# A change to a kernel

A Trainium2 kernel in Tile. Each change is traced through the code before it is run; then its result is given, and at the end why.

## The inputs

From the reference program:

~~~python
D_MODEL = 1024
BATCH = 1
SEQ = 2048
DEPTH = 1
CHUNK = 64
N_MIXERS = 4
N_HEADS = 16
HEAD_DIM = D_MODEL // N_HEADS
SB_BLOCK = 128
GMLP_BLOCK = 128
GMLP_WIDTH = 2 * D_MODEL
GMLP_GROUPS = 8
CONV_WIDTH = 3
BAND_CHUNKS = 8
REL_CLIP = 128
D_FF = -(-8 * D_MODEL // (3 * 256)) * 256
EPS = 1e-6
kernel_name = "hybrid_chunk_causal_trunk"
_drawn_inputs = setup_inputs
def setup_inputs(seed: int = 0) -> dict:
    key = jax.random.key(seed)
    ks = jax.random.split(key, 21)
    na, nb, ncv, nd = (_n_layers_of(m) for m in range(N_MIXERS))
    D = D_MODEL
    nrm = lambda k, shape: jax.random.normal(k, shape, jnp.float32)
    return {
        "x": nrm(ks[0], (BATCH, SEQ, D)),
        "c": nrm(ks[1], (BATCH, D)),
        "ada_w": _dense(ks[2], (DEPTH, D, 6 * D), D, 0.5),
        "ada_b": 0.02 * nrm(ks[3], (DEPTH, 6 * D)),
        "norm_g": 1.0 + 0.1 * nrm(ks[4], (DEPTH, 4, D)),
        "ffn_w_in": _dense(ks[5], (DEPTH, D, 2 * D_FF), D),
        "ffn_w_out": _dense(ks[6], (DEPTH, D_FF, D), D_FF),
        "sb_w_qkv": _dense(ks[7], (na, D, 3 * D), D),
        "sb_w_o": _dense(ks[8], (na, D, D), D),
        "sg_w_in": _dense(ks[9], (nb, D, 2 * GMLP_WIDTH), D),
        "sg_ln_g": 1.0 + 0.1 * nrm(ks[10], (nb, GMLP_WIDTH)),
        "sg_w_s": _dense(ks[11], (nb, GMLP_GROUPS, GMLP_BLOCK, GMLP_BLOCK), GMLP_BLOCK),
        "sg_bias": 1.0 + 0.1 * nrm(ks[12], (nb, GMLP_GROUPS, GMLP_BLOCK)),
        "sg_w_out": _dense(ks[13], (nb, GMLP_WIDTH, D), GMLP_WIDTH),
        "sc_w_in": _dense(ks[14], (ncv, D, 3 * D), D),
        "sc_conv_w": _dense(ks[15], (ncv, CONV_WIDTH, D), CONV_WIDTH),
        "sc_w_out": _dense(ks[16], (ncv, D, D), D),
        "cb_w_qkv": _dense(ks[17], (nd, D, 3 * D), D),
        "cb_rel_bias": 0.5 * nrm(ks[18], (nd, N_HEADS, 2 * REL_CLIP + 1)),
        "cb_w_o": _dense(ks[19], (nd, D, D), D),
    }
def setup_inputs(seed=0):
    import zlib
    import numpy as np
    out = dict(_drawn_inputs(seed))
    spreads = {}
    factors = {}
    for name, (base, spread) in spreads.items():
        noise = np.random.default_rng([zlib.crc32(name.encode()), seed]).standard_normal(out[name].shape)
        drawn = base * np.exp(spread * noise) if base else spread * noise
        out[name] = __import__('jax').numpy.asarray(drawn.astype(out[name].dtype))
    for name, factor in factors.items():
        out[name] = (out[name] * factor).astype(out[name].dtype)
    return out
~~~

## The kernel

This version passes the check below. Parts that the changes do not touch are left out, as marked.

~~~python
# ... lines 1 to 4 stand in the diff
from concourse.masks import make_identity
from concourse._compat import with_exitstack
F32 = mybir.dt.float32
F32R = mybir.dt.float32r
AF = mybir.ActivationFunctionType
ALU = mybir.AluOpType
PSUM = bass.MemoryType.PSUM
DRAM = bass.MemoryType.DRAM
P = 128
D = 1024
S = 2048
KC = D // P
NH = 16
HD = 64
NPAIR = NH // 2
BT = 512
NB = S // BT
FF = 2816
FC = FF // P
# ... lines 24 to 27 left out
RATE = (NPAIR * NB - AHEAD) / (NPAIR * (48 + 32 * DIAG_WEIGHT) - 24 - 8 * DIAG_WEIGHT)
VGAP = 2
BUFS = {
    "ht": 5, "whl": 4, "qt": 3, "kt": 7, "v": 7, "aT": 4, "qkn": 2, "wraw": 2,
    "tmp": 4, "w": 3, "a": 10,
}
ORDER_IN_SLOT = [
# ... lines 35 to 41 left out
def f32(ap):
    return ap.bitcast(F32)
@with_exitstack
def hybrid_trunk_kernel(
# ... lines 46 to 55 left out
    win: bass.AP,
    wout: bass.AP,
    out: bass.AP,
):
    nc = tc.nc
    const = ctx.enter_context(tc.tile_pool(name="const", bufs=1))
    dram = ctx.enter_context(tc.tile_pool(name="dram", bufs=1, space=DRAM))
# ... lines 63 to 68 left out
    mhalf = const.tile([P, 1], F32, name="mhalf")
    nc.vector.memset(mhalf, -0.5)
    g_eff = const.tile([P, 2, KC], F32, name="g_eff")
    shift = const.tile([P, 2, KC], F32, name="shift")
    c_act = const.tile([P, KC], F32, name="c_act")
    b_cols = const.tile([P, 4, KC], F32, name="b_cols")
    gc = const.tile([P, 2, KC], F32, name="gc")
    gate_rows = dram.tile([2, P, D], F32, name="gate_rows")
# ... lines 77 to 83 stand in the diff
        ms = pool.tile([P, 1], F32, name=f"{tag}_ms", tag="rms_ms", bufs=4)
        nc.vector.tensor_scalar(ms, ssq, 1.0 / D, EPS, op0=ALU.mult, op1=ALU.add)
# ... lines 86 to 95 stand in the diff
    ops = ctx.enter_context(tc.tile_pool(name="ops", bufs=2, space=PSUM))
    pps = ctx.enter_context(tc.tile_pool(name="pps", bufs=2, space=PSUM))
    ctx.enter_context(
        tc.manual_schedule(
            engines={nc.tensor.engine, nc.scalar.engine, nc.vector.engine, nc.gpsimd.engine}
        )
    )
    weights, keys, values, queries = {}, {}, {}, {}
    raws = {}
    def load_weights(p, t):
        raw = att.tile([P, KC, P], F32, name=f"wr{p}_{t}", tag="wraw", bufs=BUFS["wraw"])
        nc.sync.dma_start(raw, wqkv[p, t])
        raws[p, t] = raw
    def split_weights(p, t):
        raw = raws.pop((p, t))
        hl = att.tile([P, 2, KC, P], F32R, name=f"w{p}_{t}", tag="whl", bufs=BUFS["whl"])
        nc.scalar.copy(hl[:, 0], raw)
        nc.gpsimd.tensor_tensor(hl[:, 1], raw, f32(hl[:, 0]), op=ALU.subtract)
        weights[p, t] = hl
    def ada_load(seg, half, k0, n, tag, bufs):
        w = att.tile([P, n, BT], F32, name=f"aw{seg}_{half}_{k0}", tag=tag, bufs=bufs)
        nc.sync.dma_start(w, ada_w[seg, half, :, k0 : k0 + n])
        return w
    def ada_add(acc, w, k0, i, first):
        k = k0 + i
        scale = c_act[:, k : k + 1]
        if first:
            nc.vector.tensor_scalar(acc, w[:, i], scale, None, op0=ALU.mult)
        else:
            nc.vector.scalar_tensor_tensor(acc, w[:, i], scale, acc, op0=ALU.mult, op1=ALU.add)
    def ada_cols(sums, ps, half):
        for j in range(4):
            k = half * 4 + j
            for n, acc in enumerate(sums):
                nc.tensor.matmul(
                    ps[:, k : k + 1], acc[:, j * P : (j + 1) * P], ones[:, 0:1],
                    start=n == 0, stop=n == len(sums) - 1,
                )
    def ada_done(seg, ps, which, ks=slice(0, KC)):
        if seg % 3 == 0:
            nc.vector.tensor_tensor(
                shift[:, which, ks], ps, b_cols[:, 2 * which, ks], op=ALU.add
            )
            return
        sc = att.tile([P, KC], F32, name=f"sc{which}_{ks.start}", tag="sc", bufs=1)[:, ks]
        nc.vector.tensor_tensor(sc, ps, b_cols[:, 2 * which + 1, ks], op=ALU.add)
        nc.vector.scalar_tensor_tensor(
            g_eff[:, which, ks], sc, 1.0, gc[:, which, ks], op0=ALU.add, op1=ALU.mult
        )
    def late_modulation(segs, tag, n, ahead, waits, pool, ptag):
        chunks = [(seg, half, k0) for seg in segs for half in range(2) for k0 in range(0, KC, n)]
        loaded = []
        def load():
            if len(loaded) < len(chunks):
                loaded.append(ada_load(*chunks[len(loaded)], n, tag, BUFS[tag]))
        for _ in range(ahead):
            load()
        for at, (seg, half, k0) in enumerate(chunks):
            if ahead == 0 or at == 0:
                if ahead == 0:
                    load()
                for _ in range(waits):
                    yield
            if k0 == 0:
                acc = att.tile([P, BT], F32, name=f"aacc{seg}_{half}", tag="tmp", bufs=BUFS["tmp"])
            for i in range(n):
                ada_add(acc, loaded[at], k0, i, k0 + i == 0)
                yield
            if ahead:
                load()
            if k0 + n < KC:
                continue
            for _ in range(3):
                yield
            ps = pool.tile([P, BT], F32, name=f"ap{seg}_{half}", tag=ptag)
            if seg in (2, 5):
                g = seg // 3
                rows = att.tile([P, 2, BT], F32, name=f"gr{g}_{half}", tag="wraw", bufs=BUFS["wraw"])
                nc.sync.dma_start(rows, gate_consts[g : g + 1, half].to_broadcast((P, 2, BT)))
                nc.tensor.matmul(ps, ones, acc, start=True, stop=True)
                for _ in range(3):
                    yield
                nc.vector.tensor_tensor(rows[:, 0], ps, rows[:, 0], op=ALU.add)
                nc.vector.tensor_tensor(rows[:, 0], rows[:, 0], rows[:, 1], op=ALU.mult)
                nc.sync.dma_start(gate_rows[g, :, half * BT : (half + 1) * BT], rows[:, 0])
            else:
                ada_cols([acc], ps, half)
                yield
                sl = slice(4 * half, 4 * half + 4)
                ada_done(seg, ps[:, sl], 1, sl)
            yield
    x_tiles, x_norm, x_rstd = {}, {}, {}
    def x_load(b):
        for i in range(4):
            r0 = b * BT + i * P
            xt = att.tile([P, D], F32, name=f"x{b}_{i}", tag="v", bufs=BUFS["v"])
            nc.sync.dma_start(xt, x[r0 : r0 + P])
            x_tiles[b, i] = xt
    def x_square(b, i):
        xn = att.tile([P, D], F32, name=f"xn{b}_{i}", tag="kt", bufs=BUFS["kt"])
        x_norm[b, i] = xn
        x_rstd[b, i] = rms_scale(att, x_tiles[b, i], f"n0_{b}_{i}", junk=xn)
    def x_scale(b, i):
        nc.vector.tensor_scalar(
            x_norm[b, i], x_tiles.pop((b, i)), x_rstd.pop((b, i)), None, op0=ALU.mult
        )
    def x_turn(b, k):
        pt = tps.tile([P, BT], F32, name=f"xT{b}_{k}", tag="t")
        for i in range(4):
            nc.tensor.transpose(
                pt[:, i * P : (i + 1) * P], x_norm[b, i][:, k * P : (k + 1) * P], ident
            )
        return pt
    def modulate(hl, pt, which, k, name, how="aap"):
        full = att.tile([P, BT], F32, name=name, tag="tmp", bufs=BUFS["tmp"])
        gain, add = g_eff[:, which, k : k + 1], shift[:, which, k : k + 1]
        if how[0] == "a":
            nc.scalar.activation(full, pt, AF.Identity, bias=add, scale=gain)
        else:
            nc.vector.tensor_scalar(full, pt, gain, add, op0=ALU.mult, op1=ALU.add)
        if how[1] == "a":
            nc.scalar.copy(hl[:, 0], full)
        else:
            nc.vector.tensor_copy(hl[:, 0], full)
        eng = nc.gpsimd if how[2] == "p" else nc.vector
        eng.tensor_tensor(hl[:, 1], full, f32(hl[:, 0]), op=ALU.subtract)
    def h_load(p, b):
        h = []
        for k2 in range(KC // 2):
            ht = att.tile([P, 2, 2, BT], F32R, name=f"ht{p}_{b}_{k2}", tag="ht", bufs=BUFS["ht"])
            nc.sync.dma_start(f32(ht), h_s[b][:, 2 * k2 : 2 * k2 + 2])
            h += [ht[:, 0], ht[:, 1]]
        return h
    def project(p, b):
        h = h_load(p, b) if p > 0 else []
        begun = (p, b) == (0, 0)
        def first_norm(k):
            if k >= KC or begun:
                return
            if k % 2 == 0:
                ht = att.tile([P, 2, 2, BT], F32R, name=f"ht{p}_{b}_{k // 2}", tag="ht", bufs=BUFS["ht"])
                h.extend([ht[:, 0], ht[:, 1]])
                tiles.append(ht)
            modulate(h[k], x_turn(b, k), 0, k, f"hf{b}_{k}", HOW[b])
            if k % 2 == 1:
                nc.sync.dma_start(h_s[b][:, k - 1 : k + 1], f32(tiles[-1]))
        tiles = []
# ... lines 243 to 245 left out
        def product(t):
            w = weights[p, t]
            if begun:
                acc = first_acc[t]
            else:
                acc = pps.tile([P, BT], F32, name=f"pj{p}_{b}_{t}", tag="pj")
            ahead = b == NB - 1 and p + 1 < NPAIR
            for k in range(KC):
                if p == 0 and t == 1:
                    first_norm(k + 2)
                    if k == 0 and 0 < b < NB - 1:
                        x_load(b + 1)
                if p == 0 and t == 0 and 0 < b < NB - 1 and k >= 4:
                    x_square(b + 1, k - 4)
                if p == 0 and t == 2 and 0 < b < NB - 1 and k < 4:
                    x_scale(b + 1, k)
                if ahead and k == 0:
                    load_weights(p + 1, t)
                if ahead and k == 6:
                    split_weights(p + 1, t)
                if not begun:
                    mm3(acc, (w[:, 0, k], w[:, 1, k]), (h[k][:, 0], h[k][:, 1]), k == 0, k == KC - 1)
# ... lines 268 to 270 left out
            hl = att.tile([P, 2, BT], F32R, name=f"{tag}n{p}_{b}", tag="qkn", bufs=BUFS["qkn"])
# ... lines 272 to 275 left out
        kt = att.tile([P, 2, BT], F32R, name=f"kt{p}_{b}", tag="kt", bufs=BUFS["kt"])
# ... lines 277 to 283 left out
        qt = att.tile([P, 2, 2, BT], F32R, name=f"qt{p}_{b}", tag="qt", bufs=BUFS["qt"])
# ... lines 285 to 290 left out
        acc = yield from product(2)
        vT = att.tile([P, BT], F32, name=f"vT{p}_{b}", tag="tmp", bufs=BUFS["tmp"])
        nc.scalar.copy(vT, acc)
        for _ in range(VGAP):
            yield
        pt = pps.tile([P, 4, 2, HD], F32, name=f"vt{p}_{b}", tag="pj")
# ... lines 297 to 311 left out
    slices = 3 * KC + VGAP
# ... lines 313 to 331 left out
        for part in range(2):
# ... lines 333 to 351 left out
    def break_sticks(i, r):
        p, e, qb, sc = units[i]
        left, rest, a, n = sticks.pop((i, r))
# ... lines 355 to 372 left out
    def turn(i, j):
        p, e, qb, sc = units[i]
        rb0 = j if sc == qb else 0
        pt = tps.tile([P, BT], F32, name=f"t{i}_{j}", tag="t")
# ... lines 377 to 381 left out
    def split_high(i, j):
        p, e, qb, sc = units[i]
        t0 = j * P if sc == qb else 0
        pt = turned[i, j]
        if i >= whole_from:
            full = att.tile([P, BT], F32, name=f"aT{i}_{j}", tag="aT", bufs=BUFS["aT"])
# ... lines 388 to 391 left out
        hl = att.tile([P, 2, BT], F32R, name=f"aT{i}_{j}", tag="aT", bufs=BUFS["aT"])
        nc.scalar.copy(hl[:, 0, t0:], pt[:, t0:])
        halves[i, j] = hl, t0
    def split_low(i, j):
        if i >= whole_from:
            return
        hl, t0 = halves[i, j]
        pt = turned.pop((i, j))
# ... lines 400 to 402 left out
    def weigh_values(i, j):
        p, e, qb, sc = units[i]
        hl, t0 = halves.pop((i, j))
        if sc == qb and j == 0:
            accs[p, e, qb] = ops.tile([P, BT], F32, name=f"o{p}_{e}_{qb}", tag="o")
        acc = accs[p, e, qb]
        lhs = values[p, sc][:, j, e].rearrange("p a d -> p (a d)")
        if i >= whole_from:
            parts = [(f32(lhs), hl[:, t0:])]
        else:
            parts = [(lhs, hl[:, part, t0:]) for part in range(2)]
        for part, (vals, moving) in enumerate(parts):
            nc.tensor.matmul(
                acc[:, t0:], vals, moving,
                start=sc == qb and j == 0 and part == 0,
                stop=sc == 0 and j == 3 and part == len(parts) - 1,
            )
        if sc == 0 and j == 3:
            o = att.tile([P, BT], F32, name=f"os{p}_{e}_{qb}", tag="tmp", bufs=BUFS["tmp"])
            nc.scalar.copy(o, acc)
            for part in range(2):
                nc.sync.dma_start(
                    o_s[qb][part, p, e * HD : (e + 1) * HD], o[part * HD : (part + 1) * HD]
# ... lines 426 to 429 left out
    nc.scalar.activation(c_act, c_act, AF.Silu)
# ... lines 431 to 440 left out
    for k in range(KC):
        pt = x_turn(0, k)
        xT = att.tile([P, BT], F32, name=f"xTs{k}", tag="a", bufs=BUFS["a"])
        nc.scalar.copy(xT, pt)
        turned_x.append(xT)
    first_acc = {
        1: pps.tile([P, BT], F32, name="pj0_0_1", tag="pj"),
        0: pps.tile([P, BT], F32, name="pj0_0_0", tag="pj"),
        2: ops.tile([P, BT], F32, name="pj0_0_2", tag="o"),
    }
    first_h, stores = [], []
    for half in range(2):
        ks = slice(4 * half, 4 * half + 4)
        sums = {}
        for seg in (0, 1):
            sums[seg] = [
                att.tile([P, BT], F32, name=f"aacc{seg}_{half}_{o}", tag=tag, bufs=BUFS[tag])
                for o, tag in enumerate(("w", "a") if seg else ("w", "w"))
            ]
            for k0 in range(0, KC, 4):
                tag = "ht" if (half, seg, k0) == (1, 1, 4) else "qt"
                w = ada_load(seg, half, k0, 4, tag, BUFS[tag])
                for i in range(4):
                    ada_add(sums[seg][i % 2], w, k0, i, k0 + i < 2)
        for seg in (0, 1):
            ps = zps.tile([P, BT], F32, name=f"acol{seg}_{half}", tag="z")
            ada_cols(sums[seg], ps, half)
            ada_done(seg, ps[:, ks], 0, ks)
# ... lines 469 to 473 left out
        for k in range(4 * half, 4 * half + 4):
            if k % 2 == 0:
                ht = att.tile([P, 2, 2, BT], F32R, name=f"ht0_0_{k // 2}", tag="ht", bufs=BUFS["ht"])
                first_h += [ht[:, 0], ht[:, 1]]
            modulate(first_h[k], turned_x[k], 0, k, f"hf0_{k}", FIRST_HOW[half])
            if k % 2 == 1:
                stores.append((h_s[0][:, k - 1 : k + 1], f32(ht)))
# ... lines 481 to 486 left out
                x_scale(1, i)
        for k in range(4 * half, 4 * half + 4):
            for t in (1, 0, 2):
                w = weights[0, t]
                mm3(
                    first_acc[t], (w[:, 0, k], w[:, 1, k]),
                    (first_h[k][:, 0], first_h[k][:, 1]), k == 0, k == KC - 1,
# ... lines 494 to 502 stand in the diff
        now += 1
        for steps_left in list(beside):
            if next(steps_left, True):
                beside.remove(steps_left)
        while True:
            due = sorted(t for t in tasks if t[0] <= now)
            if not due:
                break
            tasks.remove(due[0])
            due[0][2](*due[0][3])
    banks = {"x": [(pps, "pj"), (pps, "pj"), (zps, "z"), (zps, "z")],
             "y": [(tps, "t"), (tps, "t"), (ops, "o"), (ops, "o")]}
    def bank(side, i, name):
        pool, tag = banks[side][i]
        return pool.tile([P, BT], F32, name=name, tag=tag)
    HALVES = [slice(0, BT), slice(BT, D)]
    def mean_square(ssq, tag):
        ms = att.tile([P, 1], F32, name=f"{tag}_ms", tag="rms_ms", bufs=4)
        nc.vector.tensor_scalar(ms, ssq[0], 1.0 / D, EPS, op0=ALU.mult, op1=ALU.add)
        ms2 = att.tile([P, 1], F32, name=f"{tag}_ms2", tag="rms_ms2", bufs=4)
        nc.vector.scalar_tensor_tensor(ms2, ssq[1], 1.0 / D, ms, op0=ALU.mult, op1=ALU.add)
# ... lines 524 to 526 left out
    def sum_squares(src, tag):
        junk = att.tile([P, BT], F32, name=f"{tag}_junk", tag="tmp", bufs=BUFS["tmp"])
        ssq = att.tile([P, 1], F32, name=f"{tag}_ssq", tag="rms_ssq", bufs=10)
        nc.scalar.activation(junk, src, AF.Square, accum_out=ssq)
        return ssq
    x1_tiles, x1_norm, y_ps, y_gated, y_ssq, y_rstd = {}, {}, {}, {}, {}, {}
    def x1_load(b, i):
        r0 = b * BT + i * P
        xt = att.tile([P, D], F32, name=f"xr{b}_{i}", tag="aT", bufs=BUFS["aT"])
        nc.sync.dma_start(xt, x[r0 : r0 + P])
        x1_tiles[b, i] = xt
    def y_square(b, i, half):
        acc = y_ps.pop((b, i, half))
        y_ssq[b, i, half] = sum_squares(acc, f"y{b}_{i}_{half}")
        t = att.tile([P, BT], F32, name=f"yt{b}_{i}_{half}", tag="a", bufs=BUFS["a"])
        nc.vector.tensor_tensor(t, acc, gate[half], op=ALU.mult)
        y_gated[b, i, half] = t
    def y_norm(b, i):
        y_rstd[b, i] = mean_square([y_ssq.pop((b, i, h)) for h in range(2)], f"y{b}_{i}")
    def x1_add(b, i):
        rstd, x1 = y_rstd.pop((b, i)), x1_tiles[b, i]
        for half, sl in enumerate(HALVES):
            nc.vector.scalar_tensor_tensor(
                x1[:, sl], y_gated.pop((b, i, half)), rstd, x1[:, sl], op0=ALU.mult, op1=ALU.add
            )
        r0 = b * BT + i * P
        nc.sync.dma_start(x1_s[r0 : r0 + P], x1)
    def x1_square(b, i):
        ssq = [sum_squares(x1_tiles[b, i][:, sl], f"x1{b}_{i}_{h}") for h, sl in enumerate(HALVES)]
        y_rstd[b, i] = mean_square(ssq, f"x1{b}_{i}")
    def x1_scale(b, i):
        rstd, x1 = y_rstd.pop((b, i)), x1_tiles.pop((b, i))
        for half, sl in enumerate(HALVES):
# ... lines 560 to 571 stand in the diff
            c0 = (k % 4) * P
# ... lines 573 to 586 stand in the diff
        nc.sync.dma_start(parts, o_s[b][:, k].rearrange("a p t -> p a t"))
        o_parts[b, k] = parts
    O_TAGS = [["kt"] * 3 + ["v"] * 3 + ["qkn"] * 2, ["kt"] * 4 + ["v"] * 4]
    def o_add(b, k):
        parts = o_parts.pop((b, k))
        o = att.tile([P, BT], F32, name=f"of{b}_{k}", tag="tmp", bufs=BUFS["tmp"])
        nc.vector.tensor_tensor(o, parts[:, 0], parts[:, 1], op=ALU.add)
        o_sum[b, k] = o
    def o_prep(b, k):
        o = o_sum.pop((b, k))
        tag = O_TAGS[b % 2][k]
        hl = att.tile([P, 2, BT], F32R, name=f"ohl{b}_{k}", tag=tag, bufs=BUFS[tag])
        nc.scalar.copy(hl[:, 0], o)
        nc.gpsimd.tensor_tensor(hl[:, 1], o, f32(hl[:, 0]), op=ALU.subtract)
        o_split[b, k] = hl
    w_o, wo_raw = {}, {}
    def wo_load(k):
        raw = att.tile([P, D], F32, name=f"wor{k}", tag="wraw", bufs=BUFS["wraw"])
        nc.sync.dma_start(raw, wo[k])
        wo_raw[k] = raw
    def wo_split(k):
        raw = wo_raw.pop(k)
        tag = "ht" if k < 5 else "whl"
        hl = att.tile([P, 2, D], F32R, name=f"wo{k}", tag=tag, bufs=BUFS[tag])
        nc.vector.tensor_copy(hl[:, 0], raw)
        nc.gpsimd.tensor_tensor(hl[:, 1], raw, f32(hl[:, 0]), op=ALU.subtract)
# ... lines 613 to 633 left out
    last = max(d for _, d in ORDER_IN_SLOT)
    weight = 0.0
    ahead_of_wo = lead_in()
    for s in range(4 * len(units) + last):
        if s % 4 == 0 and s // 4 < len(units):
            p, e, qb, sc = units[s // 4]
            project_to(slices * (steps.index((p, qb)) + 1) + 1)
        if s >= LATE_FROM and s % LATE_STEP == 0:
            next(late, None)
        if done == slices * len(steps) and s % WO_STEP == 0:
            next(ahead_of_wo, None)
        for stage, delay in ORDER_IN_SLOT:
            if stage == "proj":
                i = min(s // 4, len(units) - 1)
                weight += DIAG_WEIGHT if units[i][2] == units[i][3] else 1.0
                project_to(slices * AHEAD + weight * RATE * slices)
            elif 0 <= s - delay < 4 * len(units):
                stages[stage](*divmod(s - delay, 4))
    gate = []
    for half, sl in enumerate(HALVES):
        gate.append(att.tile([P, BT], F32, name=f"gate0_{half}", tag="w", bufs=BUFS["w"]))
        nc.sync.dma_start(gate[half], gate_rows[0, :, sl])
# ... lines 656 to 681 stand in the diff
        raw = raw_out.pop((b, half, g))
        hl = att.tile([P, 2, 2, BT], F32R, name=f"w2{b}_{half}_{g}", tag="ht", bufs=BUFS["ht"])
# ... lines 684 to 694 stand in the diff
                y_ps[b, i, half] = bank("x", 2 * (i % 2) + half, f"y{b}_{i}_{half}")
                for k in range(KC):
                    ts = slice(i * P, (i + 1) * P)
                    mm3(
                        y_ps[b, i, half], (o_split[b, k][:, 0, ts], o_split[b, k][:, 1, ts]),
                        (w_o[k][:, 0, sl], w_o[k][:, 1, sl]), k == 0, k == KC - 1,
                    )
                    tick()
                    n = 16 * i + 8 * half + k
                    if b + 1 < NB and n % 4 == 0 and n < 48:
                        if n // 4 < KC:
                            o_load(b + 1, n // 4)
                        if 2 <= n // 4 < KC + 2:
                            o_add(b + 1, n // 4 - 2)
                        if 3 <= n // 4 < KC + 3:
# ... lines 710 to 719 stand in the diff
            after(10, x1_square, b, i)
# ... lines 721 to 741 stand in the diff
        y = att.tile([P, BT], F32, name=f"ys{b}_{i}_{half}", tag="a", bufs=BUFS["a"])
        nc.vector.tensor_tensor(y, acc, gate2[half], op=ALU.mult)
        ys[b, i, half] = y
    def y2_norm(b, i):
# ... lines 746 to 752 stand in the diff
        rstd, t = end_rstd.pop((b, i)), x1_end.pop((b, i))
        for half, sl in enumerate(HALVES):
            y = ys.pop((b, i, half))
            nc.vector.scalar_tensor_tensor(
                t[:, sl], y, rstd, t[:, sl], op0=ALU.mult, op1=ALU.add
            )
# ... lines 759 to 766 stand in the diff
        ts = slice(i * P, (i + 1) * P)
# ... lines 768 to 818 stand in the diff
                for f in (2 * g, 2 * g + 1):
                    for i in range(4):
                        add_out(b, half, f, i)
                    if f % 2 == 0:
# ... lines 823 to 835 stand in the diff
                        add_out(b, half, f, i)
                    after(1, y2_take, b, half, i)
                    after(1, y2_norm, b, i)
                    after(3, finish_tokens, b, i)
                continue
            for i in range(4):
                after(1 + i, y2_take, b, half, i)
# ... lines 843 to 849 stand in the diff
    import numpy as np
    import concourse.bacc as bacc
    from concourse.bass_utils import run_bass_kernel_spmd as run
    get = lambda n: np.asarray(inputs[n])
    cols = lambda a: a.reshape(-1, KC, P).transpose(2, 0, 1)
    bias = get("ada_b")[0].reshape(6, D)
    gains = get("norm_g")[0]
    laid = {
# ... lines 858 to 860 left out
        "ada_b_cols": cols(bias[[0, 1, 3, 4]]),
        "g_cols": cols(gains[[0, 2]]),
        "gate_consts": np.stack([bias[[2, 5]], gains[[1, 3]]]).reshape(2, 2, 2, BT).transpose(1, 2, 0, 3),
        "wqkv": get("sb_w_qkv")[0].reshape(KC, P, 3, NPAIR, P).transpose(3, 2, 1, 0, 4),
        "wo": get("sb_w_o")[0].reshape(KC, P, D),
        "win": get("ffn_w_in")[0].reshape(KC, P, 2, FC, P).transpose(3, 1, 2, 0, 4),
        "wout": get("ffn_w_out")[0].reshape(FC // 2, 2, P, 2, BT).transpose(3, 0, 2, 1, 4),
    }
    nc = bacc.Bacc("TRN2", target_bir_lowering=False, num_devices=1, dynamic_dma_scratch_size=1024)
    arrays, args = {}, []
    for name, a in laid.items():
        a = np.ascontiguousarray(a)
        arrays[f"in_{name}"] = a
        args.append(
            nc.dram_tensor(f"in_{name}", a.shape, mybir.dt.from_np(a.dtype), kind="ExternalInput").ap()
        )
    args.append(nc.dram_tensor("out", (S, D), F32, kind="ExternalOutput").ap())
    with tile.TileContext(nc) as tc:
        hybrid_trunk_kernel(tc, *args)
    r = run(nc, [arrays], core_ids=[0])
    return r.results[0]["out"].reshape(1, S, D)
~~~

## The check

Each version is built for the chip and then run in the instruction-level simulator with its race detector on. The run must end, and the outputs must be finite and agree with the reference within bounds. A version can fail by a data race, a semaphore race, a deadlock, NaN or inf, wrong values, a read of memory that it has not written, or a refusal by the build. The simulator fills memory that was never written with NaN and refuses most reads of bytes that still belong to an earlier tile. Tile gives a tile its slot at its first write; tiles of one tag take their slots in the order in which the code first writes them, while other ready work may be reordered; a deadlock over slots is found when the kernel is built. The race detector takes semaphore waits and drains, with what follows from them, as order. Queue order serves between TensorE's matmuls and transposes, except in the row-tile case below; on another engine it does not order a compute instruction's write after an earlier compute instruction's read, whatever the distance. It also counts as data races, when nothing orders them, two engines on one PSUM bank and 32-partition quadrant, reads included; two matmuls from different row tiles of one tiling mode into one bank and quadrant; and two Pool instructions in which different Q7 cores both read or both write the same 16 partitions, the cores being counted from each operand's start partition. A wait on an engine's compute instruction covers its earlier compute instructions. Most reads of SBUF or PSUM bytes last written under another tensor's name are refused, padding included.

## Change 1, to the kernel above

~~~diff
--- before.py
+++ after.py
@@ -1,4 +1,5 @@
 from contextlib import ExitStack
+from itertools import count
 import concourse.bass as bass
 import concourse.tile as tile
 from concourse import mybir
@@ -77,7 +78,9 @@
     h_s = [dram.tile([P, KC, 2, BT], F32, name=f"h_s{b}") for b in range(NB)]
     o_s = [dram.tile([2, NPAIR, P, BT], F32, name=f"o_s{b}") for b in range(NB)]
     x1_s = dram.tile([S, D], F32, name="x1_s")
-    h2_s = [dram.tile([P, KC, 2, BT], F32, name=f"h2_s{b}") for b in range(NB)]
+    h2_s = [dram.tile([P, KC, BT], F32, name=f"h2_s{b}") for b in range(NB)]
+    h2_t = [dram.tile([P, 4, KC // 2, BT], F32, name=f"h2_t{s}") for s in range(NB // 2)]
+    act_s = [dram.tile([P, FC, 2, BT], F32, name=f"act_s{b}") for b in range(NB)]
     def rms_scale(pool, src, tag, junk):
         ssq = pool.tile([P, 1], F32, name=f"{tag}_ssq", tag="rms_ssq", bufs=10)
         nc.scalar.activation(junk, src, AF.Square, accum_out=ssq)
@@ -86,10 +89,10 @@
         rstd = pool.tile([P, 1], F32, name=f"{tag}_rstd", tag="rms_rstd", bufs=4)
         nc.gpsimd.tensor_tensor(rstd, ms, mhalf, op=ALU.pow)
         return rstd
-    def mm3(acc, lhs, rhs, first, last):
-        nc.tensor.matmul(acc, lhs[0], rhs[0], start=first, stop=False)
-        nc.tensor.matmul(acc, lhs[0], rhs[1], start=False, stop=False)
-        nc.tensor.matmul(acc, lhs[1], rhs[0], start=False, stop=last)
+    def mm3(acc, lhs, rhs, first, last, **kw):
+        nc.tensor.matmul(acc, lhs[0], rhs[0], start=first, stop=False, **kw)
+        nc.tensor.matmul(acc, lhs[0], rhs[1], start=False, stop=False, **kw)
+        nc.tensor.matmul(acc, lhs[1], rhs[0], start=False, stop=last, **kw)
     att = ctx.enter_context(tc.tile_pool(name="att", bufs=2))
     zps = ctx.enter_context(tc.tile_pool(name="zps", bufs=2, space=PSUM))
     tps = ctx.enter_context(tc.tile_pool(name="tps", bufs=2, space=PSUM))
@@ -494,9 +497,10 @@
                 )
     late = late_modulation((2,), "wraw", 2, 0, 3, pps, "pj")
     tasks = []
+    serial = count()
     now = 0
     def after(slices, fn, *args):
-        tasks.append((now + slices, len(tasks), fn, args))
+        tasks.append((now + slices, next(serial), fn, args))
     beside = []
     def tick():
         nonlocal now
@@ -560,12 +564,6 @@
             n = att.tile([P, BT], F32, name=f"x1n{b}_{i}_{half}", tag="a", bufs=BUFS["a"])
             nc.vector.tensor_scalar(n, x1[:, sl], rstd, None, op0=ALU.mult)
             x1_norm[b, i, half] = n
-    h2 = {b: [] for b in range(NB)}
-    def h2_tile(b, k2):
-        tag = "qt" if k2 < 3 else "whl"
-        ht = att.tile([P, 2, 2, BT], F32R, name=f"h2t{b}_{k2}", tag=tag, bufs=BUFS[tag])
-        h2[b] += [ht[:, 0], ht[:, 1]]
-        return ht
     def h2_turn(b, k):
         pt = tps.tile([P, BT], F32, name=f"h2T{b}_{k}", tag="t")
         for i in range(4):
@@ -573,14 +571,11 @@
             nc.tensor.transpose(
                 pt[:, i * P : (i + 1) * P], x1_norm[b, i, k // 4][:, c0 : c0 + P], ident
             )
-        if b == 0:
-            if k % 2 == 0:
-                h2_tile(b, k // 2)
-            modulate(h2[b][k], pt, 1, k, f"h2f{b}_{k}")
-        else:
-            hl = att.tile([P, 2, BT], F32R, name=f"h2{b}_{k}", tag="aT", bufs=BUFS["aT"])
-            modulate(hl, pt, 1, k, f"h2f{b}_{k}")
-            nc.sync.dma_start(h2_s[b][:, k], f32(hl))
+        full = att.tile([P, BT], F32, name=f"h2f{b}_{k}", tag="tmp", bufs=BUFS["tmp"])
+        nc.scalar.activation(
+            full, pt, AF.Identity, bias=shift[:, 1, k : k + 1], scale=g_eff[:, 1, k : k + 1]
+        )
+        nc.sync.dma_start(h2_s[b][:, k], full)
     o_parts, o_sum, o_split = {}, {}, {}
     def o_load(b, k):
         parts = att.tile([P, 2, BT], F32, name=f"op{b}_{k}", tag="wraw", bufs=BUFS["wraw"])
@@ -656,26 +651,99 @@
     for step in ahead_of_wo:
         pass
     x1_load(0, 0)
-    raw_in, w_in, raw_out, w_out = {}, {}, {}, {}
-    def in_load(b, f):
-        if (b, f) == (0, 0):
-            raw = []
-            for t in range(2):
-                raw.append(att.tile([P, KC, P], F32, name=f"wir0_0_{t}", tag="wraw", bufs=BUFS["wraw"]))
-                nc.sync.dma_start(raw[t], win[f, :, t])
+    H4 = KC // 2
+    PRODUCTS = [1, 5, 6, 3, 7, 2, 4]
+    PAIRS = [(1, 5), (6, 3), (7, 2), (4,)]
+    RIGHT_TAGS = [
+        ("kt", "kt"), ("kt", "v"), ("v", "v"), ("qt",), ("qt",), ("qt",),
+        ("kt", "kt"), ("kt", "kt"), ("v", "v"), ("v", "v"),
+        ("whl",), ("whl",), ("whl",), ("whl",),
+    ]
+    sums_t = {}
+    def sums_load(s, kt):
+        if s == 0:
+            t = att.tile([P, 4, BT], F32, name=f"ts{s}_{kt}", tag="qt", bufs=BUFS["qt"])
+            parts = t[:, 0:2], t[:, 2:4]
         else:
-            both = att.tile([P, 2, KC, P], F32, name=f"wir{b}_{f}", tag="whl", bufs=BUFS["whl"])
-            nc.sync.dma_start(both, win[f])
-            raw = [both[:, 0], both[:, 1]]
-        raw_in[b, f] = raw
-    def in_split(b, f, t):
-        raw = raw_in[b, f][t]
-        hl = att.tile([P, 2, KC, P], F32R, name=f"wi{b}_{f}_{t}", tag="ht", bufs=BUFS["ht"])
-        nc.scalar.copy(hl[:, 0], raw)
-        nc.vector.tensor_tensor(hl[:, 1], raw, f32(hl[:, 0]), op=ALU.subtract)
-        w_in[b, f, t] = hl
+            parts = [
+                att.tile([P, 2, BT], F32, name=f"ts{s}_{kt}_{j}", tag="aT", bufs=BUFS["aT"])
+                for j in range(2)
+            ]
+        for j, part in enumerate(parts):
+            nc.sync.dma_start(part, h2_s[2 * s + j].rearrange("p (h k) t -> p k h t", h=2)[:, kt])
+        sums_t[s, kt] = parts
+    def sums_make(s, kt):
+        (r0, r1), sub = sums_t[s, kt], ALU.subtract
+        nc.gpsimd.tensor_tensor(r1[:, 1], r1[:, 1], r1[:, 0], op=sub)
+        nc.gpsimd.tensor_tensor(r1[:, 0], r1[:, 0], r0[:, 0], op=sub)
+        nc.gpsimd.tensor_tensor(r0[:, 0], r1[:, 1], r0[:, 0], op=ALU.add)
+        nc.gpsimd.tensor_tensor(r0[:, 1], r0[:, 1], r0[:, 0], op=sub)
+    def sums_store(s, kt):
+        r0, r1 = sums_t.pop((s, kt))
+        nc.sync.dma_start(h2_t[s][:, 0:2, kt], r0)
+        nc.sync.dma_start(h2_t[s][:, 2:4, kt], r1)
+    def right_source(s, product, k2):
+        lo, hi = slice(2 * k2, 2 * k2 + 2), slice(H4 + 2 * k2, H4 + 2 * k2 + 2)
+        return {
+            1: h2_s[2 * s][:, lo], 2: h2_s[2 * s][:, hi], 3: h2_s[2 * s + 1][:, hi],
+            4: h2_t[s][:, 1, lo], 5: h2_t[s][:, 2, lo], 6: h2_t[s][:, 0, lo], 7: h2_t[s][:, 3, lo],
+        }[product]
+    right_raw, right = {}, {}
+    def right_load(s, m):
+        product, k2 = PRODUCTS[m // 2], m % 2
+        raw = att.tile([P, 2, BT], F32, name=f"rr{s}_{m}", tag="aT", bufs=BUFS["aT"])
+        nc.sync.dma_start(raw, right_source(s, product, k2))
+        right_raw[s, m] = raw
+    def right_split(s, m):
+        raw = right_raw.pop((s, m))
+        product, k2 = PRODUCTS[m // 2], m % 2
+        tags = RIGHT_TAGS[m]
+        if len(tags) == 2:
+            parts = [
+                att.tile([P, 2, BT], F32R, name=f"r{s}_{m}_{j}", tag=t, bufs=BUFS[t])
+                for j, t in enumerate(tags)
+            ]
+        else:
+            t = att.tile([P, 2, 2, BT], F32R, name=f"r{s}_{m}", tag=tags[0], bufs=BUFS[tags[0]])
+            parts = [t[:, 0], t[:, 1]]
+        for j, hl in enumerate(parts):
+            nc.scalar.copy(hl[:, 0], raw[:, j])
+            nc.vector.tensor_tensor(hl[:, 1], raw[:, j], f32(hl[:, 0]), op=ALU.subtract)
+            right[s, product, 2 * k2 + j] = hl
+    groups = [(s, f) for s in range(NB // 2) for f in range(FC)]
+    left_raw, left_sum, left = {}, {}, {}
+    def left_load(n):
+        for t, tag in enumerate(("wraw", "qkn")):
+            raw = att.tile([P, KC, P], F32, name=f"wi{n}_{t}", tag=tag, bufs=BUFS[tag])
+            nc.sync.dma_start(raw, win[groups[n][1], :, t])
+            left_raw[n, t] = raw
+    def left_make(n, pair):
+        g, u = left_raw[n, 0], left_raw[n, 1]
+        g_lo, g_hi, u_lo, u_hi = g[:, :H4], g[:, H4:], u[:, :H4], u[:, H4:]
+        tag = "whl" if (n, pair) == (0, 0) else "ht"
+        hl = att.tile([P, 2, 2, H4, P], F32R, name=f"l{n}_{pair}", tag=tag, bufs=BUFS[tag])
+        def summed(name, a, b, op):
+            t = att.tile([P, H4, P], F32, name=f"ls{n}_{name}", tag="tmp", bufs=BUFS["tmp"])
+            nc.gpsimd.tensor_tensor(t, a, b, op=op)
+            left_sum[n, name] = t
+            return t
+        sources = {
+            1: lambda: g_lo,
+            5: lambda: summed(5, u_lo, u_hi, ALU.add),
+            6: lambda: summed(6, left_sum.pop((n, 5)), g_lo, ALU.subtract),
+            3: lambda: summed(3, g_hi, left_sum.pop((n, 6)), ALU.subtract),
+            7: lambda: summed(7, g_lo, u_lo, ALU.subtract),
+            2: lambda: g_hi,
+            4: lambda: u_hi,
+        }
+        for j, product in enumerate(PAIRS[pair]):
+            src = sources[product]()
+            nc.scalar.copy(hl[:, j, 0], src)
+            nc.vector.tensor_tensor(hl[:, j, 1], src, f32(hl[:, j, 0]), op=ALU.subtract)
+            left[n, product] = hl[:, j]
+    w_out, raw_out = {}, {}
     def out_load(b, half, g):
-        raw = att.tile([P, 2, BT], F32, name=f"w2r{b}_{half}_{g}", tag="whl", bufs=BUFS["whl"])
+        raw = att.tile([P, 2, BT], F32, name=f"w2r{b}_{half}_{g}", tag="qt", bufs=BUFS["qt"])
         nc.sync.dma_start(raw, wout[half, g])
         raw_out[b, half, g] = raw
     def out_split(b, half, g):
@@ -684,11 +752,14 @@
         nc.scalar.copy(hl[:, 0], raw)
         nc.vector.tensor_tensor(hl[:, 1], raw, f32(hl[:, 0]), op=ALU.subtract)
         w_out[b, half, g] = hl
-    def h2_load(b):
-        for k2 in range(KC // 2):
-            ht = h2_tile(b, k2)
-            nc.sync.dma_start(f32(ht), h2_s[b][:, 2 * k2 : 2 * k2 + 2])
-    beside.append(late_modulation((3, 4), "qt", 4, 3, 3, ops, "o"))
+    ACT_TAGS = ["kt"] * 7 + ["v"] * 7 + ["aT"] * 4 + ["qkn"] * 2 + ["wraw"] * 2
+    act = {}
+    def act_load(b, f):
+        tag = ACT_TAGS[f]
+        hl = att.tile([P, 2, BT], F32R, name=f"act{b}_{f}", tag=tag, bufs=BUFS[tag])
+        nc.sync.dma_start(f32(hl), act_s[b][:, f])
+        act[b, f] = hl
+    beside.append(late_modulation((3, 4, 5), "qt", 4, 3, 3, ops, "o"))
     for b in range(NB):
         for i in range(4):
             for half, sl in enumerate(HALVES):
@@ -710,10 +781,21 @@
                             o_prep(b + 1, n // 4 - 3)
                     if n % 16 == 8 and (b, i) != (NB - 1, 3):
                         x1_load(*divmod(4 * b + i + 1, 4))
-                    if b == NB - 1 and i == 3 and half == 1 and k in (2, 4):
-                        in_split(0, 0, k // 2 - 1)
-                    if b == NB - 1 and i == 0 and n == 8:
-                        in_load(0, 0)
+                    if b == NB - 2 and n >= 44 and n % 5 == 4:
+                        kt = (n - 44) // 5
+                        sums_load(0, kt)
+                        after(8, sums_make, 0, kt)
+                        after(14, sums_store, 0, kt)
+                    if b == NB - 1:
+                        if n == 2:
+                            left_load(0)
+                        if n == 12:
+                            left_load(1)
+                        if n % 8 == 4 and n < 56:
+                            right_load(0, n // 8)
+                            after(6, right_split, 0, n // 8)
+                        if n == 46:
+                            left_make(0, 0)
                 after(1, y_square, b, i, half)
             after(2, y_norm, b, i)
             after(7, x1_add, b, i)
@@ -721,21 +803,7 @@
             after(16, x1_scale, b, i)
         for k in range(KC):
             after(19 + H2_STEP * k, h2_turn, b, k)
-    act, gu, w2acc, ys, ys_ssq, x1_end, end_rstd = {}, {}, {}, {}, {}, {}, {}
-    ACT_TAGS = ["kt"] * 7 + ["v"] * 7 + ["aT"] * 4 + ["qkn"] * 2 + ["wraw"] * 2
-    gate_sg, gate_full = {}, {}
-    def act_silu(b, f):
-        sg = att.tile([P, BT], F32, name=f"sg{b}_{f}", tag="tmp", bufs=BUFS["tmp"])
-        nc.scalar.activation(sg, gu.pop((b, f, 0)), AF.Silu)
-        gate_sg[b, f] = sg
-    def act_mult(b, f):
-        full = att.tile([P, BT], F32, name=f"af{b}_{f}", tag="a", bufs=BUFS["a"])
-        nc.vector.tensor_tensor(full, gu.pop((b, f, 1)), gate_sg.pop((b, f)), op=ALU.mult)
-        tag = ACT_TAGS[f]
-        hl = att.tile([P, 2, BT], F32R, name=f"act{b}_{f}", tag=tag, bufs=BUFS[tag])
-        nc.scalar.copy(hl[:, 0], full)
-        nc.vector.tensor_tensor(hl[:, 1], full, f32(hl[:, 0]), op=ALU.subtract)
-        act[b, f] = hl
+    w2acc, ys, ys_ssq, x1_end, end_rstd = {}, {}, {}, {}, {}
     def y2_take(b, half, i):
         acc = w2acc.pop((b, half, i))
         ys_ssq[b, i, half] = sum_squares(acc, f"ys{b}_{i}_{half}")
@@ -746,7 +814,7 @@
         end_rstd[b, i] = mean_square([ys_ssq.pop((b, i, h)) for h in range(2)], f"ys{b}_{i}")
     def x1_reload(b, i):
         r0 = b * BT + i * P
-        t = att.tile([P, D], F32, name=f"xe{b}_{i}", tag="v", bufs=BUFS["v"])
+        t = att.tile([P, D], F32, name=f"xe{b}_{i}", tag="whl", bufs=BUFS["whl"])
         nc.sync.dma_start(t, x1_s[r0 : r0 + P])
         x1_end[b, i] = t
     def finish_tokens(b, i):
@@ -759,8 +827,6 @@
         r0 = b * BT + i * P
         nc.sync.dma_start(out[r0 : r0 + P], t)
     gate2 = []
-    side = "x"
-    other = {"x": "y", "y": "x"}
     GO = FC // 2
     def add_out(b, half, f, i):
         hl = w_out[b, half, f // 2][:, :, f % 2]
@@ -768,51 +834,109 @@
         mm3(w2acc[b, half, i], (act[b, f][:, 0, ts], act[b, f][:, 1, ts]),
             (hl[:, 0], hl[:, 1]), f == 0, f == FC - 1)
         tick()
+    def keep(src, name, tag):
+        t = att.tile([P, BT], F32, name=name, tag=tag, bufs=BUFS[tag])
+        nc.scalar.copy(t, src)
+        return t
+    def put_act(s, f, j, full):
+        hl = att.tile([P, 2, BT], F32R, name=f"ao{s}_{f}_{j}", tag="aT", bufs=BUFS["aT"])
+        nc.scalar.copy(hl[:, 0], full)
+        nc.gpsimd.tensor_tensor(hl[:, 1], full, f32(hl[:, 0]), op=ALU.subtract)
+        nc.sync.dma_start(act_s[2 * s + j][:, f], f32(hl))
+    got = {}
+    def taken(n, product, banks_of):
+        s, f = groups[n]
+        x, y, w = banks_of
+        if product == 1:
+            got[n, 1] = keep(x, f"p1_{n}", "a")
+        elif product == 5:
+            got[n, 5] = keep(y, f"p5_{n}", "w")
+        elif product == 6:
+            got[n, 6] = keep(x, f"p6_{n}", "w")
+        elif product == 3:
+            gate1 = got[n, 6]
+            nc.vector.tensor_tensor(gate1, y, gate1, op=ALU.add)
+            nc.scalar.activation(gate1, gate1, AF.Silu)
+        elif product == 7:
+            up1 = got[n, 5]
+            nc.vector.tensor_tensor(up1, x, up1, op=ALU.add)
+        elif product == 2:
+            gate0 = got[n, 1]
+            nc.vector.tensor_tensor(gate0, w, gate0, op=ALU.add)
+            nc.scalar.activation(gate0, gate0, AF.Silu)
+            gate1, up1 = got[n, 6], got.pop((n, 5))
+            nc.gpsimd.tensor_tensor(gate1, gate1, up1, op=ALU.mult)
+        else:
+            full = got.pop((n, 1))
+            nc.vector.tensor_tensor(full, x, full, op=ALU.mult)
+            put_act(s, f, 1, got.pop((n, 6)))
+            put_act(s, f, 0, full)
+    left_make(0, 1)
+    for m in range(7, 10):
+        right_load(0, m)
+    for n, (s, f) in enumerate(groups):
+        banks_of = [bank("x", at, f"s{at}_{n}") for at in (n % 2, 2, 3)]
+        at_end = f == FC - 1
+        for at, product in enumerate(PRODUCTS):
+            acc = banks_of[{1: 0, 6: 0, 7: 0, 4: 0, 5: 1, 3: 1, 2: 2}[product]]
+            for k in range(H4):
+                hl, r = left[n, product], right[s, product, k]
+                mm3(acc, (hl[:, 0, k], hl[:, 1, k]), (r[:, 0], r[:, 1]),
+                    k == 0 and product in (1, 5, 2), k == H4 - 1, skip_group_check=True)
+                tick()
+                t = 4 * at + k
+                if n == 0:
+                    if t in (0, 4):
+                        left_make(0, 2 + t // 4)
+                    if t % 2 == 0 and t < 14:
+                        right_split(0, 7 + t // 2)
+                        if 10 + t // 2 < 14:
+                            right_load(0, 10 + t // 2)
+                if t == 3 and n + 2 < len(groups):
+                    left_load(n + 2)
+                if n + 1 < len(groups) and t % 8 == 2:
+                    left_make(n + 1, t // 8)
+                if s == 0 and 3 <= f < 3 + H4:
+                    if t == 5:
+                        sums_load(1, f - 3)
+                    if t == 17:
+                        sums_make(1, f - 3)
+                    if t == 25:
+                        sums_store(1, f - 3)
+                if s == 0 and at_end and t >= 2 and t % 2 == 0:
+                    m = t // 2 - 1
+                    right_load(1, m)
+                if s == 0 and at_end and t >= 8 and t % 2 == 0:
+                    right_split(1, t // 2 - 4)
+                if s == 1 and f == 0 and t < 8 and t % 2 == 0:
+                    right_split(1, 10 + t // 2)
+                    if t == 0:
+                        right_load(1, 13)
+                if n + 1 == len(groups):
+                    if t == 13:
+                        out_load(0, 0, 0)
+                    if t == 15:
+                        out_load(0, 0, 1)
+                    if t == 23:
+                        out_split(0, 0, 0)
+                    if t in (6, 7, 8):
+                        act_load(0, t - 6)
+            after(1, taken, n, product, banks_of)
+    for half, sl in enumerate(HALVES):
+        gate2.append(att.tile([P, BT], F32, name=f"gate1_{half}", tag="w", bufs=BUFS["w"]))
+        nc.sync.dma_start(gate2[half], gate_rows[1, :, sl])
+    for f in range(3, FC):
+        act_load(0, f)
     for b in range(NB):
-        if b == 0:
-            in_load(0, 1)
-        for f in range(FC):
-            for t in range(2):
-                acc = bank(side, 2 * (f % 2) + t, f"gu{b}_{f}_{t}")
-                gu[b, f, t] = acc
-                hl = w_in.pop((b, f, t))
-                for k in range(KC):
-                    mm3(acc, (hl[:, 0, k], hl[:, 1, k]), (h2[b][k][:, 0], h2[b][k][:, 1]),
-                        k == 0, k == KC - 1)
-                    tick()
-                    if k == 1 and t == 0:
-                        if f + 2 < FC:
-                            in_load(b, f + 2)
-                        elif f + 2 == FC:
-                            out_load(b, 0, 0)
-                        else:
-                            out_load(b, 0, 1)
-                    if k == 4:
-                        if f + 1 < FC:
-                            in_split(b, f + 1, t)
-                        elif t == 1:
-                            out_split(b, 0, 0)
-            after(1, act_silu, b, f)
-            after(2, act_mult, b, f)
-            if b == 0 and f == 1:
-                beside.append(late_modulation((5,), "ht", 4, 0, 8, ops, "o"))
-            if b == 0 and f == 12:
-                assert not beside
-                for half, sl in enumerate(HALVES):
-                    gate2.append(att.tile([P, BT], F32, name=f"gate1_{half}", tag="w", bufs=BUFS["w"]))
-                    nc.sync.dma_start(gate2[half], gate_rows[1, :, sl])
-        if b + 1 < NB:
-            h2_load(b + 1)
         for half in range(2):
-            use = other[side] if half == 0 else side
             for i in range(4):
-                w2acc[b, half, i] = bank(use, i, f"y2{b}_{half}_{i}")
+                w2acc[b, half, i] = bank("yx"[half], i, f"y2{b}_{half}_{i}")
             for g in range(GO):
                 n = half * GO + g
                 if n + 2 < 2 * GO:
                     out_load(b, *divmod(n + 2, GO))
                 elif b + 1 < NB:
-                    in_load(b + 1, n + 2 - 2 * GO)
+                    out_load(b + 1, 0, n + 2 - 2 * GO)
                 closing = b == NB - 1 and half == 1
                 if closing and g >= GO - 2:
                     continue
@@ -823,13 +947,15 @@
                         if n + 1 < 2 * GO:
                             out_split(b, *divmod(n + 1, GO))
                         elif b + 1 < NB:
-                            in_split(b + 1, 0, 0)
+                            out_split(b + 1, 0, 0)
                     elif closing and g == GO - 3:
                         out_split(b, half, GO - 1)
-                    elif n + 1 == 2 * GO and b + 1 < NB:
-                        in_split(b + 1, 0, 1)
+                    if half == 1 and b + 1 < NB and f >= 1:
+                        act_load(b + 1, f - 1)
                 if half == 1 and 5 <= g < 9:
                     x1_reload(b, g - 5)
+            if half == 1 and b + 1 < NB:
+                act_load(b + 1, FC - 1)
             if closing:
                 for i in range(4):
                     for f in range(FC - 4, FC):
@@ -843,7 +969,6 @@
         for i in range(4) if b + 1 < NB else ():
             after(5, y2_norm, b, i)
             after(10 + 2 * i, finish_tokens, b, i)
-        side = other[side]
     while tasks:
         tick()
 def kernel(**inputs):
~~~

### Trace

1. Hunks in order.
- Import of `count`; `after` takes `next(serial)` as tie-break.
- DRAM: `h2_s` becomes unsplit `[P, KC, BT]`; `h2_t` and `act_s` are new.
- `mm3` forwards `**kw`.
- `h2_tile` removed; `h2_turn` writes one F32 "tmp" tile and stores it.
- New `sums_*` ("qt", "aT"), `right_*` ("aT" raw; "kt", "v", "qt", "whl"), `left_*` ("wraw", "qkn", "tmp", "ht", "whl"), `act_load`; `out_load` moves to "qt"; late modulation takes segments 3, 4, 5.
- The output-projection loop issues `sums_load(0, ·)` in b=2, and `left_load`, `right_load`, `left_make(0, 0)` in b=3.
- `x1_reload` moves to "whl".
- A seven-product loop on the "pj" and "z" banks replaces the gate/up loop; the down loop reloads `act`.

2. Algebra. Write a, b for the low and high halves of `h2_s[2s]`, and c, d for those of `h2_s[2s+1]`. `sums_make` leaves r1 = (c−a, d−c), r0 = (d−c+a, b−d+c−a).
- P1 = g_lo·a; P5 = (u_lo+u_hi)(c−a); P6 = (u_lo+u_hi−g_lo)(d−c+a); P3 = (g_hi+g_lo−u_lo−u_hi)·d; P7 = (g_lo−u_lo)(d−c); P2 = g_hi·b; P4 = u_hi(b−d+c−a).
- Bank x holds P1, then +P6, +P7, +P4; y holds P5, then +P3; w holds P2.
- gate0 = P1+P2 = g_lo·a + g_hi·b.
- gate1 = P1+P6+P5+P3: a and c terms leave g_lo·c, d terms leave g_hi·d.
- up1 = P1+P6+P7+P5 = u_lo·c + u_hi·d.
- up0 = P1+P6+P7+P4 = u_lo·a + u_hi·b.
All four match the plain products.

3. PSUM. `start` is set only for products 1, 5, 2, each the first write into its bank. The Trainium skill, "PSUM — Partial Sum Buffer", states that `last_mm` leaves the written-bits set and that a synchronised mid-group read is allowed, so products 6, 7, 4, 3 add. `taken(n, 4)` fires at t=0 of group n+1, whose x takes the other "pj" slot; y and w of group n are read before group n+1 writes them at t=4 and t=20. Every GpSimd operand in `taken`, `summed` and `sums_make` is in SBUF, and each VectorE add has one PSUM input.

4. DRAM order. Ticks run 64 per block; `h2_turn(b, k)` is traced 19 + `H2_STEP`·k ticks after block b ends. `H2_STEP` is among the lines left out. `sums_load(0, kt)` at n=44+5kt of b=2 reads k=kt and kt+4 of `h2_s[1]`, needing 19+4·`H2_STEP` ≤ 45 at kt=0; this cannot be settled from the printed lines. `sums_store(0, kt)` lands at tick 59+5kt, so kt=3 at tick 10 of b=3. The first `h2_t` read is m=2 at n=20 (kt 0, 1), then m=3 at n=28 (kt 2, 3): both after the stores.

5. Which tags fill up in b=3? `O_TAGS[1]` puts 4 "kt" and 4 "v" tiles of `o_split` there until the block ends. m=0..2 add 3 "kt" and 3 "v": 7 of 7 each. m=3..5 take the three "qt" slots, free once `sums_store(0, 3)` is done. m=6 splits at tick 59 and needs two more "kt" while `o_split[3, k]` is still read at n=56..63. Those matmuls wait only on banks whose `y_square` was traced earlier, so the split merely stalls. "whl": `w_o[5..7]` hold 3 slots and `l0_0` takes the fourth. "wraw" and "qkn" each carry two left raws, with no `o_load` in b=3.

6. "aT" in b=3 (4 slots, in `BUFS`). Writes: xr3_0, rr0 (n=4), xr3_1 (8), rr1, rr2, xr3_2 (24), rr3, rr4, xr3_3 (40), rr5, rr6. An x tile lives until `x1_scale`, 16 ticks after its i ends; a raw lives 6 ticks. At n=24 the live set is xr3_0, xr3_1, rr2, xr3_2: 4, which fits. At n=28 rr2 has been split (tick 27), so rr3 fits. At n=40: xr3_1, rr4, xr3_2, xr3_3, again 4.

7. After the loop `now` is 64 relative to b=3. Pending: `x1_scale(3, 2)`, queued at now=48 for tick 64, has just run. xr3_3 stays until `x1_scale(3, 3)` at tick 80. `right_load(0, 7..9)` take the other three slots, so "aT" is full with xr3_3, rr7, rr8, rr9.

8. Group 0 on "aT". t=0: `right_split(0, 7)` frees rr7, rr10 loads. t=2, 4, 6 do the same up to rr13. No overflow arises from the raws. `x1_add(3, 3)` at tick 71 only stores from xr3_3.

9. Group 0 on "whl". Holders: `w_o[5..7]`, released when block 3's matmuls end, and `l0_0`, read through product 5 (t=7). `right_split` m=10, 11, 12 at t=6, 8, 10 take the three freed slots; m=13 at t=12 takes the slot of `l0_0`, free after t=7. These four stay live for all of s=0.

10. "ht" (5 slots). `left_make(0, 1)` after the loop takes a slot freed by `w_o[0..4]`. Then l0_2 (t=0), l0_3 (t=4), l1_0 (t=2), l1_1 (t=10): five. l1_2 at t=18 needs l0_1 gone, read through product 3 (t=15): free. l1_3 at t=26 needs l0_2, read through t=23: free. A middle group repeats this: at t=2 live are ln_0..ln_3 plus the new one; at t=10 ln_0 is done. `out_split(0, 0, 0)` at t=23 of the last group fits.

11. "tmp" and raws. `summed` 5 is held from t=2 to t=10, 6 lives inside one call, beside `h2f` and junk tiles; at most 3 of 4. `left_load(n+2)` at t=3 needs raw n released: its last reader is pair 3, traced at t=26 of group n−1. For n=0 pair 3 (`u_hi`, "qkn") is traced at t=4, after `left_load(2)` at t=3. Does the DMA's wait close a cycle? The manual schedule lists four engines and not `nc.sync`. `left_make(0, 3)` on ScalarE and VectorE follows `right_split(0, 8)` at t=2, whose raw was loaded earlier, and needs no later DMA. The wait resolves.

12. The s=0 to s=1 hand-over at f=21. `right_split(1, m)` at t=8+2m: m=0 needs two "kt", freed by product 1 (t≤3). m=1, 2 use slots of products 1 and 5 (t≤7). m=3..5 at t=14, 16, 18 use "qt", freed after t=7 and t=11. m=6, 7 at t=20, 22 use product 3's "kt"; m=8 at t=24 and m=9 at t=26 use "v" freed by t=19. m=10..13 follow in group 22 at t=0..6 on "whl", each before use at t≥20. Raws in "aT": loads every 2 ticks from t=2, splits from t=8, with the load traced first, so 4 live at each even t. At t=0 of this group `put_act` for group 20 takes two slots, released by stores that need no later work.

13. Into group 22: at t=26 rr12 loads and m=9 splits, leaving rr10, rr11, rr12. At t=0 the `tick` runs `taken(21, 4)`: two `put_act` tiles share the one spare slot in turn, the second waiting on the first's store, which was traced before it. Then m=10 splits and rr13 loads. Tight, but acyclic.

14. Last group and tail. `act_load(0, 0..2)` at t=6..8 take "kt": s=1 holds 7; product 1 frees 3 by t=3 (m=0 twice, m=1 once). `out_load` at t=13, 15 uses "qt" freed by t=11. After the loop `taken(43, 4)` is still pending. `gate2` takes two "w" slots while p6_43 holds one: 3 of 3. `act_load(0, 14..17)` then claim all four "aT" slots, with `ACT_TAGS[14:18]` = "aT". The first `add_out` tick traces `put_act(1, 21, ·)`, whose ScalarE copy needs an "aT" slot written after those four in code order.

15. Those four act tiles are read in both halves of b=0, so they release only at half 1, f=14..17. ScalarE keeps traced order under `manual_schedule`, so `out_split(0, 0, 1)`, traced after the blocked copy, cannot run. The g=1 matmuls need that weight, so f=14 is never reached and no "aT" slot frees. The cycle is closed.

16. Weighing. Algebra, banks and earlier slot counts close; step 4 stays open and would show only at run time. The "aT" cycle of steps 14–15 holds on every schedule, and a deadlock over slots is found at build. The forecast is a deadlock.

Verdict before the run: it deadlocks (chance of passing: 7 in 100).

### Result

The version deadlocked.

~~~text
DeadlockException: Deadlock detected!
Tile gr1_1_18487 (needed by I-18488, InstDMACopy from kernel.py::177) is waiting for a slot of tag 'wraw' of pool 'att' (bufs=2); all of that tag's slots are held by op2_3_18446, op2_4_18476.
Tile xr2_0_18801 (needed by I-18802, InstDMACopy from kernel.py::540) is waiting for a slot of tag 'aT' of pool 'att' (bufs=4); all of that tag's slots are held by xr1_0_18302, xr1_1_18416, xr1_2_18559, xr1_3_18698.
Tile h2T0_3_18606 (needed by I-18607, InstMatmult from kernel.py::571) is waiting for a slot of tag 't' of pool 'tps' (bufs=2); all of that tag's slots are held by h2T0_1_18529, h2T0_2_18579.
If the tiles on a line above must be live at the same time, raise bufs= for their tag or give some of them another tag.
  line 1003, in kernel: with tile.TileContext(nc) as tc:
~~~

## Trying a fix

`gr1_1` waits on "wraw" while `op2_3` and `op2_4` hold both slots; "aT" and "t" on the next lines likely stall behind it. Appending segment 5 to `late_modulation((3, 4, 5), ...)` moves its gate rows beside `o_load`. `gr1_1` is traced at tick 82, b=1 n=17, and its VectorE add at n=20, before that step's `o_add(2, 3)`. The add needs the row DMA, the DMA needs `op2_3` released, and the release sits later on VectorE. The rows need a tag without `o_load` tiles; "qt" holds at most two remaining modulation chunks then, and segment 2 keeps "wraw". Steps 14 and 15 hold too: the last `put_act` copies queue behind four "aT" act tiles. It must be traced before those loads, so one `tick()` goes after the product loop.

~~~diff
--- before.py
+++ after.py
@@ -174,5 +174,5 @@
             if seg in (2, 5):
                 g = seg // 3
-                rows = att.tile([P, 2, BT], F32, name=f"gr{g}_{half}", tag="wraw", bufs=BUFS["wraw"])
+                rows = att.tile([P, 2, BT], F32, name=f"gr{g}_{half}", tag=tag, bufs=BUFS[tag])
                 nc.sync.dma_start(rows, gate_consts[g : g + 1, half].to_broadcast((P, 2, BT)))
                 nc.tensor.matmul(ps, ones, acc, start=True, stop=True)
@@ -923,4 +923,5 @@
                         act_load(0, t - 6)
             after(1, taken, n, product, banks_of)
+    tick()
     for half, sl in enumerate(HALVES):
         gate2.append(att.tile([P, BT], F32, name=f"gate1_{half}", tag="w", bufs=BUFS["w"]))
~~~

At `gr1_0` only the last two chunks remain in "qt", and at `gr1_1` none, so neither row DMA waits on later VectorE work; `sums_load` starts a block later. The added tick traces `taken(43, 4)` first, so the act loads on "aT" wait only for stores already traced. No tile grows. The risk is another slot cycle or wrong values hidden behind the first stop, chiefly around the b=3 hand-over, whose counts come out full but acyclic. Chance of passing: 77 in 100.

The patched version passed the check.

The pass confirms that no slot cycle is left at build and that the outputs agree; it was not run on a chip. The patch cures the fault and keeps segment 5 beside the output projection. It gives up one "qt" slot to each row tile, and the act loads that follow the product loop are traced after the last `put_act` calls. No run tested the added `tick()` alone, so the "aT" cycle that it removes is argued from the trace.

## Why change 1 failed

The rule: on an engine that keeps traced order, a write or read of a tile that waits for a slot must not be traced ahead of that engine's own instruction that frees the slot. It comes from the code's order and from `manual_schedule`, which lists VectorE. Before the change, segment 5 started at `b == 0 and f == 1` of the gate/up loop, after every `o_load`, so no such holder stood in the way.

On a chip. The build stops while the instructions are being ordered, so no program exists and nothing reaches a chip.

On a chip. The build stops while the instructions are being ordered, so no program exists and nothing reaches a chip.

The trace in hindsight. The outcome was reached by a wrong cause. Step 1 listed "segments 3, 4, 5", but no step traced them; step 5 counted "wraw" in b=3 alone. Steps 14–15 decided the forecast with a later "aT" cycle, which no run showed: the build stopped earlier, and the patched version traces `taken(43, 4)` before those act loads.

Step 8, "only stores from xr3_3": `x1_add` also updates that tile in place, though it takes no new slot. Step 16, "earlier slot counts close": "wraw" deadlocks at b=1, n=17.

Step 4 rested on the left-out `H2_STEP`; the pass of the patched version, which leaves those lines alone, settles that the loads read written data. Step 15 assumed traced order under `manual_schedule`; the message fits that.

To carry over. When a change moves or lengthens a generator stepped by `tick()` in a manually scheduled Tile kernel, count its yields to place each tile's first write, and list the holders of that tag at that tick. If the tag is full, check that the instruction that must free a slot does not wait, through the traced order of a listed engine or through data, for the new tile's first write or for one of its readers.
